# A change to a kernel

A Trainium2 kernel in Tile. Each change is traced through the code before it is run; then its result is given, and at the end why.

## The inputs

From the reference program:

~~~python
D_MODEL = 1024
BATCH = 1
SEQ = 2048
DEPTH = 1
DEC_BATCH = 8
DEC_SEQ = 8
PAST_LEN = 16384
PAGE_SIZE = 128
D_MIX = 2 * D_MODEL
W_POOL = D_MIX // 2
W_LRU = D_MIX - W_POOL
POOL_WINDOWS = (2, 4, 8, 16)
N_POOL_GROUPS = 4
POOL_GROUP = W_POOL // N_POOL_GROUPS
POOL_BUF = 15
LRU_HEADS = 8
LRU_HEAD_DIM = W_LRU // LRU_HEADS
CONV_WIDTH = 4
CONV_BUF = CONV_WIDTH - 1
LRU_C = 8.0
NORM_EPS = 1e-6
D_IN = 2 * W_POOL + 2 * W_LRU
kernel_name = "hymba_pool_rglru_decoder_step"
_drawn_inputs = setup_inputs
def setup_inputs(seed: int = 0) -> dict:
    key = jax.random.key(seed)
    ks = jax.random.split(key, 20)
    f32 = jnp.float32
    a0 = jax.random.uniform(ks[15], (DEPTH, W_LRU), f32, 0.9, 0.999)
    a_base = a0 ** (1.0 / LRU_C)
    return {
        "x_prompt": jax.random.normal(ks[0], (BATCH, SEQ, D_MODEL), f32),
        "x_sample": jax.random.normal(ks[1], (DEC_BATCH, DEC_SEQ, D_MODEL), f32),
        "state_pool": jax.random.normal(ks[2], (DEPTH, DEC_BATCH, POOL_BUF, W_POOL), f32),
        "state_conv": jax.random.normal(ks[3], (DEPTH, DEC_BATCH, CONV_BUF, W_LRU), f32),
        "state_lru": 0.5 * jax.random.normal(ks[4], (DEPTH, DEC_BATCH, W_LRU), f32),
        "norm_pre": 1.0 + 0.1 * jax.random.normal(ks[5], (DEPTH, D_MODEL), f32),
        "norm_post": 1.0 + 0.1 * jax.random.normal(ks[6], (DEPTH, D_MODEL), f32),
        "w_in": jax.random.normal(ks[7], (DEPTH, D_MODEL, D_IN), f32) * D_MODEL ** -0.5,
        "pool_w": jax.random.normal(ks[8], (DEPTH, N_POOL_GROUPS, POOL_GROUP, POOL_GROUP), f32) * POOL_GROUP ** -0.5,
        "pool_scale": 1.0 + 0.1 * jax.random.normal(ks[9], (DEPTH, W_POOL), f32),
        "conv_w": jax.random.normal(ks[10], (DEPTH, CONV_WIDTH, W_LRU), f32) * CONV_WIDTH ** -0.5,
        "conv_b": 0.02 * jax.random.normal(ks[11], (DEPTH, W_LRU), f32),
        "lru_wa": jax.random.normal(ks[12], (DEPTH, LRU_HEADS, LRU_HEAD_DIM, LRU_HEAD_DIM), f32) * LRU_HEAD_DIM ** -0.5,
        "lru_ba": 0.02 * jax.random.normal(ks[13], (DEPTH, W_LRU), f32),
        "lru_wx": jax.random.normal(ks[14], (DEPTH, LRU_HEADS, LRU_HEAD_DIM, LRU_HEAD_DIM), f32) * LRU_HEAD_DIM ** -0.5,
        "lru_bx": 0.02 * jax.random.normal(ks[16], (DEPTH, W_LRU), f32),
        "lru_lam": jnp.log(a_base) - jnp.log1p(-a_base),
        "w_out": jax.random.normal(ks[17], (DEPTH, D_MIX, D_MODEL), f32) * D_MIX ** -0.5,
    }
def setup_inputs(seed=0):
    import zlib
    import numpy as np
    out = dict(_drawn_inputs(seed))
    spreads = {}
    factors = {'lru_ba': 8.0, 'lru_bx': 7.673}
    for name, (base, spread) in spreads.items():
        noise = np.random.default_rng([zlib.crc32(name.encode()), seed]).standard_normal(out[name].shape)
        drawn = base * np.exp(spread * noise) if base else spread * noise
        out[name] = __import__('jax').numpy.asarray(drawn.astype(out[name].dtype))
    for name, factor in factors.items():
        out[name] = (out[name] * factor).astype(out[name].dtype)
    return out
~~~

## The kernel

This version passes the check below. Parts that the changes do not touch are left out, as marked.

~~~python
import math
from contextlib import ExitStack
import numpy as np
import concourse.bass as bass
import concourse.tile as tile
from concourse import mybir
from concourse._compat import with_exitstack
F32 = mybir.dt.float32
F32R = mybir.dt.float32r
I32 = mybir.dt.int32
AF = mybir.ActivationFunctionType
ALU = mybir.AluOpType
P = 128
D = 1024
KT = D // P
T_P = 2048
N_S, S_S = 8, 8
T_ALL = T_P + N_S * S_S
CW = 426
CHUNKS = [(s, min(s + CW, T_ALL)) for s in range(0, T_ALL, CW)]
NCH = len(CHUNKS)
LAST = NCH - 1
XO = 16
XR = [(s - (XO if e == T_ALL else 0), e) for s, e in CHUNKS]
assert all(b - a <= CW for a, b in XR)
PW = T_P - CHUNKS[LAST][0]
PB = 15
CB = 3
SP_ST = PB + S_S
SC_ST = CB + S_S
W_LRU_LAST = PW + N_S * SC_ST
TW = max(PB + CW, W_LRU_LAST, 512)
EW = max(PB + CW, PB + PW + N_S * SP_ST, 512)
NG = 4
WINDOWS = (2, 4, 8, 16)
NH = 8
NBLK = 16
EPS = 1e-6
LOG2E = 1.4426950408889634
LN2_HI = 0.693359375
LN2_LO = -2.12194440e-4
ROUND = 12582912.0
PIECE = 512
C_SCALE, C_CW, C_CB, C_BA, C_BX, C_LAM, C_NP = 0, 8, 40, 48, 56, 64, 72
N_PAR = 80
WIN_LATE = (3,)
T3, T1, T2, T4 = range(4)
# ... lines 48 to 56 stand in the diff
    tc: tile.TileContext,
    xt: bass.AP,
    x: bass.AP,
    w_in: bass.AP,
    w_pt: bass.AP,
    pool_w: bass.AP,
    lru_w: bass.AP,
    w_out: bass.AP,
    par: bass.AP,
    norm_post: bass.AP,
    st_pool: bass.AP,
    st_conv: bass.AP,
    st_lru: bass.AP,
    y: bass.AP,
    o_pool: bass.AP,
    o_conv: bass.AP,
    o_lru: bass.AP,
):
    nc = tc.nc
    sb = ctx.enter_context(tc.tile_pool(name="sb", bufs=1))
    ps = ctx.enter_context(tc.tile_pool(name="ps", bufs=4, space=bass.MemoryType.PSUM))
    def t_tile(name, dtype=F32):
        return sb.tile([P, TW], dtype, tag="t", bufs=T_BUFS, name=name)
    def e_tile(name):
        return sb.tile([P, EW], F32, tag="e", bufs=E_BUFS, name=name)
    def raw_tile(name):
        return sb.tile([P, 512], F32, tag="raw", bufs=RAW_BUFS, name=name)
    def half_tile(name, dtype=F32R):
        return sb.tile([P, 2, 4 * P], dtype, tag="whl", bufs=8, name=name)
    def z_psum(name):
        return ps.tile([P, 512], F32, tag="z", bufs=4, name=name)
    def s_psum(name):
        return ps.tile([P, 512], F32, tag="s", bufs=4, name=name)
    def split(hi, lo, src, hi_eng, lo_eng):
        if hi_eng is nc.scalar:
            hi_eng.copy(out=hi, in_=src)
        else:
            hi_eng.tensor_copy(out=hi, in_=src)
        lo_eng.tensor_tensor(out=lo, in0=src, in1=hi.bitcast(F32), op=ALU.subtract)
    nc.scalar.preload_act_table_set("natural_log_exp_and_others")
    parT = sb.tile([P, N_PAR], F32, name="parT")
    def col(base, i):
        return parT[:, base + i:base + i + 1]
    ones = sb.tile([P, P], F32, name="ones")
    nc.vector.memset(ones, 1.0)
    epsT = sb.tile([P, 2], F32, name="epsT")
# ... lines 103 to 108 stand in the diff
    lam4 = sb.tile([P, NH], F32, name="lam4")
    def softplus4():
        lam = parT[:, C_LAM:C_LAM + NH]
        V = nc.vector
        s8 = sb.tile([P, 6, NH], F32, name="s8")
        n8 = sb.tile([P, NH], I32, name="n8")
        z, n, r, q, e, m = (s8[:, i, :] for i in range(6))
        V.tensor_scalar(out=m, in0=lam, scalar1=-1.0, scalar2=0.0, op0=ALU.mult, op1=ALU.max)
        V.scalar_tensor_tensor(out=z, in0=lam, scalar=-1.0, in1=lam, op0=ALU.mult, op1=ALU.max)
        V.tensor_scalar(out=n, in0=z, scalar1=LOG2E, scalar2=126.0, op0=ALU.mult, op1=ALU.min)
        V.tensor_scalar(out=n, in0=n, scalar1=ROUND, scalar2=-ROUND, op0=ALU.add, op1=ALU.add)
        V.scalar_tensor_tensor(out=r, in0=n, scalar=LN2_HI, in1=z, op0=ALU.mult, op1=ALU.subtract)
        V.scalar_tensor_tensor(out=r, in0=n, scalar=LN2_LO, in1=r, op0=ALU.mult, op1=ALU.add)
        V.tensor_scalar(out=r, in0=r, scalar1=-1.0, scalar2=None, op0=ALU.max)
        V.tensor_scalar(out=q, in0=r, scalar1=1.0 / math.factorial(8), scalar2=None, op0=ALU.mult)
        for i in range(7, 0, -1):
            V.scalar_tensor_tensor(out=q, in0=q, scalar=1.0 / math.factorial(i), in1=r, op0=ALU.add, op1=ALU.mult)
        V.tensor_scalar(out=n, in0=n, scalar1=-1.0, scalar2=127.0, op0=ALU.mult, op1=ALU.add)
        V.tensor_copy(out=n8, in_=n)
        V.tensor_scalar(out=n8, in0=n8, scalar1=23, scalar2=None, op0=ALU.logical_shift_left)
        V.scalar_tensor_tensor(out=e, in0=q, scalar=1.0, in1=n8.bitcast(F32), op0=ALU.add, op1=ALU.mult)
        V.tensor_scalar(out=q, in0=e, scalar1=2.0, scalar2=None, op0=ALU.add)
        V.reciprocal(out=q, in_=q)
        V.tensor_tensor(out=e, in0=e, in1=q, op=ALU.mult)
        V.tensor_tensor(out=r, in0=e, in1=e, op=ALU.mult)
        V.tensor_scalar(out=q, in0=r, scalar1=1.0 / 15, scalar2=None, op0=ALU.mult)
        for i in range(6, 0, -1):
            V.scalar_tensor_tensor(out=q, in0=q, scalar=1.0 / (2 * i + 1), in1=r, op0=ALU.add, op1=ALU.mult)
        V.scalar_tensor_tensor(out=q, in0=q, scalar=1.0, in1=e, op0=ALU.add, op1=ALU.mult)
        V.scalar_tensor_tensor(out=q, in0=q, scalar=2.0, in1=m, op0=ALU.mult, op1=ALU.add)
        V.tensor_scalar(out=lam4, in0=q, scalar1=4.0, scalar2=None, op0=ALU.mult)
    mixed = tc.dram_tile([P, NBLK, T_ALL], F32, name="mixed")
    def load_w(blk):
        t = []
        for h in range(2):
            r = raw_tile(f"wr{blk}_{h}")
            nc.sync.dma_start(out=r, in_=w_in[blk, :, 512 * h:512 * (h + 1)])
            t.append(half_tile(f"w{blk}_{h}"))
            split(t[h][:, 0, :], t[h][:, 1, :], r, nc.scalar, nc.gpsimd)
        return t
    def load_small(src, n, name):
        r = raw_tile(name + "r")
        nc.sync.dma_start(out=r[:, :n], in_=src)
        return split_small(r, n, name)
    def split_small(r, n, name):
        t = sb.tile([P, 2, 512], F32R, tag="sw", bufs=1, name=name)
        split(t[:, 0, :n], t[:, 1, :n], r[:, :n], nc.scalar, nc.gpsimd)
        return t
    wtd = tc.dram_tile([P, 4, KT, PIECE], F32, name="wtd")
    s2d = tc.dram_tile([P, N_PAIR, 2, PIECE], F32, name="s2d")
    def tp_tile(name):
        return sb.tile([P, 512], F32, tag="tp", bufs=4, name=name)
    def half_slot(name, dtype):
        return sb.tile([P, KT * CW], dtype, tag="xn", bufs=2 * NCH, name=name)
    xn = [None] * NCH
    xraw = [None] * NCH
    def load_x(c, k0, k1):
        lo, hi = XR[c]
        W = hi - lo
        if xraw[c] is None:
            xraw[c] = half_slot(f"xr{c}", F32)
        dst = xraw[c][:, k0 * W:k1 * W].rearrange("p (k t) -> p k t", t=W)
        return nc.sync.dma_start(out=dst, in_=xt[:, k0:k1, lo:hi])
    def x_part(c, k):
        lo, hi = XR[c]
        W = hi - lo
        if xraw[c] is not None:
            return xraw[c][:, k * W:(k + 1) * W]
# ... lines 177 to 197 stand in the diff
        los = []
        def lo():
            if los:
                p, src = los.pop(0)
                lo_part(c, p, src, lo_engs[p.start // W * len(lo_engs) // KT])
        for k in range(KT):
            src = x_part(c, k)
            last = nc.vector.scalar_tensor_tensor(
                out=src, in0=src, scalar=col(C_NP, k), in1=r, op0=ALU.mult, op1=ALU.mult)
            n = 1 if xraw[c] is None or (c == 1 and k < 2) else 2
            if n == 1 or k % 2:
                k0 = k + 1 - n
                if n == 2:
# ... lines 211 to 218 stand in the diff
        return last
    def lo_part(c, p, src, eng):
        eng.tensor_tensor(out=xn[c][1][:, p], in0=src, in1=xn[c][0][:, p].bitcast(F32), op=ALU.subtract)
    def w_k(w, k):
        if len(w) == 2:
            return (w[k // 4][:, i, (k % 4) * P:(k % 4 + 1) * P] for i in range(2))
        o = k % 2 * 256 + w[4] * P
        return (w[k // 2][:, i, o:o + P] for i in range(2))
    def z_k(out, w, c, k, ext=False):
        W = XR[c][1] - XR[c][0]
        o = 0 if ext or c < LAST else XO
        wh, wl = w_k(w, k)
        xh, xl = (xn[c][i][:, k * W + o:(k + 1) * W] for i in range(2))
        nc.tensor.matmul(out, lhsT=wh, rhs=xh, start=(k == 0), stop=False)
        nc.tensor.matmul(out, lhsT=wh, rhs=xl, start=False, stop=False)
        nc.tensor.matmul(out, lhsT=wl, rhs=xh, start=False, stop=(k == KT - 1))
    def z_matmul(w, c, name, ext=False):
        lo, hi = XR[c] if ext else CHUNKS[c]
        out = z_psum(name)[:, :hi - lo]
        for k in range(KT):
            z_k(out, w, c, k, ext)
        return out
    def mm3(out, terms):
        n = len(terms)
        for i, (wh, wl, ah, al) in enumerate(terms):
            nc.tensor.matmul(out, lhsT=wh, rhs=ah, start=(i == 0), stop=False)
            nc.tensor.matmul(out, lhsT=wh, rhs=al, start=False, stop=False)
            nc.tensor.matmul(out, lhsT=wl, rhs=ah, start=False, stop=(i == n - 1))
    def seq8(ap, base, stride, off, n):
        return ap[:, base:base + N_S * stride].rearrange("p (s t) -> p s t", t=stride)[:, :, off:off + n]
    def hist_tile(name):
        return sb.tile([P, 16], F32, tag="hist", bufs=4, name=name)
    def pool_evac(blk, j, c, Z, hist, rs):
        E = e_tile(f"e{blk}_{c}")
        W = CHUNKS[c][1] - CHUNKS[c][0]
# ... lines 254 to 257 left out
        if rs is not None:
            nc.vector.tensor_tensor(out=E[:, PB:PB + W], in0=Z, in1=rs, op=ALU.mult)
        elif c < LAST:
            nc.scalar.copy(out=E[:, PB:PB + W], in_=Z)
        else:
            if hist is None:
                nc.scalar.copy(out=E[:, 0:PB + PW], in_=Z[:, XO - PB:XO + PW])
                Z = Z[:, XO:]
            else:
                nc.scalar.copy(out=E[:, PB:PB + PW], in_=Z[:, :PW])
            nc.scalar.copy(
# ... lines 269 to 271 left out
            sp = sb.tile([P, N_S, PB], F32, tag="sp", bufs=2, name=f"sp{blk}")
# ... lines 273 to 275 left out
        if c < (LAST if blk < 2 else LAST - 1):
            nh = hist_tile(f"hp{blk}_{c}")
            nc.gpsimd.tensor_copy(out=nh[:, :PB], in_=E[:, CW:CW + PB])
        return E, nh
    def pool_window(blk, g, c, E):
        w = WINDOWS[g]
        L = PB + CW if c < LAST else PB + PW + N_S * SP_ST
        src, sh = E, 1
        cur = None
        while sh < w:
            dst = (t_tile if g == 0 and c < LAST else e_tile)(f"s{blk}_{c}_{sh}")
            last = 2 * sh == w
            first = PB if last else 2 * sh - 1
            nc.vector.tensor_tensor(
                out=dst[:, first:L], in0=src[:, first:L], in1=src[:, first - sh:L - sh], op=ALU.add
# ... lines 291 to 293 left out
        d = t_tile(f"d{blk}_{c}")
        W = CHUNKS[c][1] - CHUNKS[c][0]
        if c < LAST:
            nc.vector.scalar_tensor_tensor(
                out=d[:, :W], in0=S[:, PB:PB + W], scalar=1.0 / w, in1=E[:, PB:PB + W],
                op0=ALU.mult, op1=ALU.subtract)
        else:
# ... lines 301 to 303 left out
            nc.vector.scalar_tensor_tensor(
                out=d[:, PW:W].rearrange("p (s t) -> p s t", t=S_S),
                in0=seq8(S, PB + PW, SP_ST, PB, S_S), scalar=1.0 / w,
                in1=seq8(E, PB + PW, SP_ST, PB, S_S), op0=ALU.mult, op1=ALU.subtract)
            op = sb.tile([P, N_S + 1, PB], F32, tag="op", bufs=1, name=f"op{blk}")
# ... lines 309 to 311 left out
        if c == 0:
            f = t_tile(f"df{blk}")
            nc.vector.tensor_tensor(out=f[:, :w - 1], in0=S[:, PB:PB + w - 1], in1=rcnt[:, :w - 1], op=ALU.mult)
            nc.vector.tensor_tensor(out=d[:, :w - 1], in0=f[:, :w - 1], in1=E[:, PB:PB + w - 1], op=ALU.subtract)
        if g and c < LAST:
            return d[:, :W]
        dh = t_tile(f"dh{blk}_{c}", F32R)
        dl = t_tile(f"dl{blk}_{c}", F32R)
        split(dh[:, :W], dl[:, :W], d[:, :W], nc.scalar, nc.gpsimd)
        return dh[:, :W], dl[:, :W]
    stores = []
    def pool_mm(g, c, ds, sgs, pw):
        Ys = []
        for j in range(2):
            Y = s_psum(f"y{2 * g + j}_{c}")[:, :CHUNKS[c][1] - CHUNKS[c][0]]
# ... lines 327 to 329 left out
            Ys.append(Y)
        return Ys
    def pool_out(g, c, sgs, Ys):
        lo, hi = CHUNKS[c]
        for j in range(2):
# ... lines 335 to 337 left out
            stores.append(nc.sync.dma_start(out=mixed[:, blk, lo:hi], in_=sgs[j]))
    def load_pw(g):
        return load_small(pool_w[g], 512, f"pw{g}")
    def fold_load(g, q):
        r = raw_tile(f"wt{g}_{q}")
        nc.sync.dma_start(out=r, in_=w_pt[g, q])
        h = sb.tile([P, EW], F32R, tag="e", bufs=E_BUFS, name=f"wth{g}_{q}")[:, :512]
        l = sb.tile([P, 512], F32R, tag="raw", bufs=RAW_BUFS, name=f"wtl{g}_{q}")
        split(h, l, r, nc.scalar, nc.gpsimd)
        return h, l
    def fold_mm(g, q, hr, pw):
        F = s_psum(f"f{g}_{q}")
# ... lines 350 to 358 left out
    def w_combos():
        for k in range(KT):
            r = {}
            for i, j in ((0, 0), (1, 1), (0, 1), (1, 0)):
                r[i, j] = tp_tile(f"wo{k}_{i}{j}")
# ... lines 364 to 381 left out
    def pool_direct(g, c, ds, sgs):
        lo, hi = CHUNKS[c]
        for j in range(2):
# ... lines 385 to 387 left out
            stores.append(nc.sync.dma_start(out=mixed[:, blk, lo:hi], in_=sgs[j]))
    def pool_tail(g, c, ds, sgs, pw):
        pool_out(g, c, sgs, pool_mm(g, c, ds, sgs, pw))
    def conv_stage(b, c, U, hist):
        W = CHUNKS[c][1] - CHUNKS[c][0]
        E = e_tile(f"u{b}_{c}")
        n = W if c < LAST else W_LRU_LAST
        if c < LAST:
            nc.scalar.copy(out=E[:, CB:CB + W], in_=U)
        else:
            nc.scalar.copy(out=E[:, CB:CB + PW], in_=U[:, :PW])
            nc.scalar.copy(
# ... lines 400 to 406 left out
        if c == LAST:
            nc.gpsimd.tensor_copy(out=seq8(E, CB + PW, SC_ST, 0, CB), in_=stc[:, b])
        xs = e_tile(f"xs{b}_{c}")[:, :n]
        nc.scalar.activation(
            out=xs, in_=U if c < LAST else E[:, CB:CB + n], func=AF.Identity,
            scale=col(C_CW + 8 * CB, b), bias=col(C_CB, b))
        for k in range(CB):
            nc.vector.scalar_tensor_tensor(
                out=xs, in0=E[:, k:k + n], scalar=col(C_CW + 8 * k, b), in1=xs, op0=ALU.mult, op1=ALU.add)
        nh = None
        if c < LAST:
            nh = hist_tile(f"hu{b}_{c}")
            nc.gpsimd.tensor_copy(out=nh[:, :CB], in_=E[:, CW:CW + CB])
# ... lines 420 to 424 left out
    def conv_split(b, c, xs):
        n = xs.shape[-1]
        xh = t_tile(f"xh{b}_{c}", F32R)[:, :n]
        xl = t_tile(f"xl{b}_{c}", F32R)[:, :n]
        split(xh, xl, xs, nc.scalar, nc.gpsimd)
        return xh, xl
    def gate_matmuls(b, c, xh, xl):
        lw = lws[:, :, 256 * (b % 2):256 * (b % 2) + 256]
        n = xh.shape[-1]
        R = s_psum(f"r{b}_{c}")[:, :n]
        I = s_psum(f"i{b}_{c}")[:, :n]
        mm3(R, [(lw[:, 0, 0:P], lw[:, 1, 0:P], xh, xl)])
        mm3(I, [(lw[:, 0, P:2 * P], lw[:, 1, P:2 * P], xh, xl)])
        return R, I
    def lru_gates(b, c, xs, R, I):
        n = xs.shape[-1]
        rv = half_tile(f"rv{b}_{c}", F32)
        r, v = rv[:, 0, :n], rv[:, 1, :n]
        gi = t_tile(f"tg{b}_{c}")[:, :n]
        nc.scalar.activation(out=r, in_=R, func=AF.Sigmoid, bias=col(C_BA, b))
        nc.scalar.activation(out=gi, in_=I, func=AF.Sigmoid, bias=col(C_BX, b))
        nc.scalar.activation(out=r, in_=r, func=AF.Tanh, scale=lam4[:, b:b + 1])
        nc.scalar.activation(out=v, in_=r, func=AF.Identity, bias=ones[:, 0:1])
        nc.gpsimd.tensor_tensor(out=gi, in0=gi, in1=xs, op=ALU.mult)
        return r, gi, v
    def lru_scan(b, c, r, gi, v, prev_h):
# ... lines 451 to 454 left out
        nc.scalar.activation(out=v, in_=v, func=AF.Identity, scale=2.0, bias=neg1)
        if c == LAST:
# ... lines 457 to 459 left out
        nc.vector.tensor_tensor_scan(
            out=h, data0=v, data1=gi, initial=0.0 if c == 0 else prev_h, op0=ALU.mult, op1=ALU.add)
        nh = None
        if c < LAST:
            nh = hist_tile(f"hh{b}_{c}")[:, 0:1]
            nc.gpsimd.tensor_copy(out=nh, in_=h[:, CW - 1:CW])
        return h, nh
    def lru_out(b, c, h, sg):
        lo, hi = CHUNKS[c]
        W = hi - lo
        if c < LAST:
            nc.gpsimd.tensor_tensor(out=sg, in0=sg, in1=h, op=ALU.mult)
        else:
            nc.gpsimd.tensor_copy(out=ol[:, b, 0:1], in_=h[:, PW - 1:PW])
            nc.gpsimd.tensor_copy(
                out=ol[:, b, 1:].rearrange("p (s t) -> p s t", t=1), in_=seq8(h, PW, SC_ST, SC_ST - 1, 1))
            nc.gpsimd.tensor_tensor(out=sg[:, :PW], in0=sg[:, :PW], in1=h[:, :PW], op=ALU.mult)
            s3 = sg[:, PW:W].rearrange("p (s t) -> p s t", t=S_S)
            nc.gpsimd.tensor_tensor(out=s3, in0=s3, in1=seq8(h, PW, SC_ST, CB, S_S), op=ALU.mult)
    def lru_store(s):
        b, c = STEPS[s]
        lo, hi = CHUNKS[c]
        nc.sync.dma_start(out=mixed[:, 8 + b, lo:hi], in_=S[s]["sg"])
    V, G, A = nc.vector, nc.gpsimd, nc.scalar
    WST = {0: 0, 1: 1, 8: 2}
    wst = half_slot("wst", F32)
    w9r = [raw_tile(f"w9r{h}") for h in range(2)]
    wt = {b: [half_tile(f"w{b}_{h}") for h in range(2)] for b in (0, 1, 8, 9)}
    wA, wB = wt[0] + wt[1], wt[8] + wt[9]
    def stage_w(b, h0, h1):
        o = 1024 * WST[b]
        nc.sync.dma_start(out=wst[:, o + 512 * h0:o + 512 * h1], in_=w_in[b, :, 512 * h0:512 * h1])
    def w_src(b, h):
        return wst[:, 1024 * WST[b] + 512 * h:1024 * WST[b] + 512 * (h + 1)] if b in WST else w9r[h]
    def w_hi(b, h, eng):
        (eng.copy if eng is A else eng.tensor_copy)(out=wt[b][h][:, 0, :], in_=w_src(b, h))
    def w_lo(b, h, eng):
        eng.tensor_tensor(out=wt[b][h][:, 1, :], in0=w_src(b, h), in1=wt[b][h][:, 0, :].bitcast(F32), op=ALU.subtract)
    xg = [None] * KT
    def x_g(k):
        xg[k] = t_tile(f"x0g{k}")[:, :CW]
        V.tensor_scalar(out=xg[k], in0=x_part(0, k), scalar1=col(C_NP, k), scalar2=None, op0=ALU.mult)
    def x_hi(k):
        A.copy(out=xn[0][0][:, k * CW:(k + 1) * CW], in_=xg[k])
# ... lines 504 to 519 stand in the diff
    with tc.manual_schedule():
        stage_w(0, 0, 1)
        load_x(0, 0, 1)
        nc.sync.dma_start(out=parT, in_=par)
        load_x(0, 1, 2)
        stage_w(1, 0, 1)
        load_x(0, 2, 4)
        stage_w(0, 1, 2)
        load_x(0, 4, 6)
# ... lines 529 to 539 stand in the diff
        w_hi(0, 0, A)
        w_lo(0, 0, V)
        x_g(0)
        x_hi(0)
        x_g(1)
# ... lines 545 to 551 stand in the diff
        x_hi(2)
        x_g(3)
        x_hi(3)
        x_lo(2, V)
# ... lines 556 to 562 stand in the diff
        x_hi(5)
        x_lo(4, V)
        x_g(6)
        x_hi(6)
        x_lo(5, G)
        w_hi(1, 1, V)
# ... lines 569 to 600 stand in the diff
            if k < KT:
# ... lines 602 to 634 stand in the diff
            V.tensor_tensor(out=sg, in0=Z0[2 + j], in1=r0, op=ALU.mult)
            sgs0.append(sg)
        for j in range(2):
            ds0.append(pool_window(j, 0, 0, Es[j]))
# ... lines 639 to 652 stand in the diff
            W = CHUNKS[c][1] - CHUNKS[c][0]
            Z = [z_psum(f"v{j}_{c}")[:, :W] for j in range(2)]
            E, ds, sgs = [None, None], [], []
            def evac(j):
                E[j], prev[j] = pool_evac(j, j, c, Z[j], prev[j], None)
            def gate(j):
                Zg = z_psum(f"g{j}_{c}")[:, :W]
                for k in range(KT):
# ... lines 661 to 672 stand in the diff
            if c == 1:
# ... lines 674 to 696 stand in the diff
                    z_k(Z[1], wt[1], c, k)
                evac(1)
            Ys = pool_mm(*pend)
# ... lines 700 to 706 stand in the diff
                ds.append(pool_window(len(ds), 0, c, E[len(ds)]))
            pool_out(0, c - 1, pend[3], Ys)
            if c == LAST:
                Ys = pool_mm(0, c, ds, sgs, pw0)
                pw = load_pw(1)
# ... lines 712 to 719 stand in the diff
                silus()
                fold_mm(1, 0, hr[0], pw)
                pool_out(0, c, sgs, Ys)
            pend = (0, c, ds, sgs, pw0)
    for q in range(1, 4):
        fold_q(1, q, pw)
    for j in range(2):
        load_in(wB[2 * j:2 * j + 2], 10 + j)
    combos = w_combos()
    for g in range(1, NG):
        prevE = [None, None]
        for c in range(NCH):
            with tc.issue_after(stores[-1].ins):
                for _ in range(3):
                    next(combos, None)
            W = CHUNKS[c][1] - CHUNKS[c][0]
            ds, sgs = [], []
            def values():
                for j in range(2):
                    blk = 2 * g + j
                    Z = z_matmul(wA[2 * j:2 * j + 2] if c == LAST else wA + [j], c, f"v{blk}_{c}", c == LAST)
                    if c == LAST and g + 1 == NG:
                        wv.append(load_w(16 + 8 * j))
                    E, prevE[j] = pool_evac(blk, j, c, Z, prevE[j], None)
                    ds.append(pool_window(blk, g, c, E))
            def gate_blocks():
                for j in range(2):
                    blk = 2 * g + j
                    Z = z_matmul(wB[2 * j:2 * j + 2], c, f"g{blk}_{c}")
                    if c == LAST and g + 1 < NG:
                        load_in(wB[2 * j:2 * j + 2], blk + 10)
                    sg = t_tile(f"sg{blk}_{c}")[:, :W]
                    nc.scalar.activation(out=sg, in_=Z, func=AF.Silu)
                    sgs.append(sg)
# ... lines 754 to 760 left out
            else:
                wv = []
                values()
                if c == LAST - 1:
# ... lines 765 to 767 left out
            if c < LAST:
# ... lines 769 to 771 left out
    late = sb.tile([P, LATE], F32, tag="late", bufs=1, name="late")
# ... lines 773 to 779 left out
    with tc.issue_after(last.ins):
        softplus4()
    TILES = [(s, min(s + P, T_ALL)) for s in range(0, T_ALL, P)]
    SHORT = len(TILES) - 1
    def w_job(blk, h, box):
# ... lines 785 to 788 left out
        def work(r, lo_eng):
            t = half_tile(f"w{blk}_{h}")
            box.setdefault(blk, []).append(t)
# ... lines 792 to 804 left out
    for b in range(NH):
        js = [[], [], [], [], []]
        if b == 0:
            js[0].append(gate_w_job(0))
        if b + 1 < NH:
            js[0].append(gate_w_job(b + 1))
            js[1].append(w_job(17 + b, 0, w_box))
            js[2].append(w_job(17 + b, 1, w_box))
# ... lines 813 to 820 left out
    def region(r, k, i):
        p = r * KT + k
        if p // PER_SLOT not in wslots:
            wslots[p // PER_SLOT] = half_slot(f"ws{p // PER_SLOT}", F32R)
# ... lines 825 to 840 left out
    def load_region(r, j, k0, k1, lo_eng=None):
        for k in range(k0, k1):
            w_split(r, k, w_load(j, k), lo_eng)
    def acc(i):
        while len(acc_t) <= i:
            j = len(acc_t)
            if j < 2 * ACC_SLOT:
                if j % ACC_SLOT == 0:
                    acc_slot[0] = half_slot(f"ac{j}", F32)
                o = j % ACC_SLOT * PIECE
                acc_t.append(acc_slot[0][:, o:o + PIECE])
            else:
                acc_t.append(t_tile(f"ac{j}")[:, :PIECE])
        return acc_t[i]
    ACC_SLOT = KT * CW // PIECE
    acc_slot = [None]
    def stage(name, e):
        return (raw_tile, tp_tile)[e](name)
    def load_a(i, q, e):
        lo, hi = TILES[i]
        r = stage(f"a{i}_{q}_{e}", e)
        b0 = 8 * q + 4 * e
        nc.sync.dma_start(out=r.rearrange("p (b t) -> p b t", t=P), in_=mixed[:, b0:b0 + 4, lo:hi])
        return r
    def fg_tile(name, dtype=F32R):
        return sb.tile([P, 2, 512], dtype, tag="fg", bufs=1, name=name)
# ... lines 867 to 870 left out
    def tt(out, a, b, op=ALU.subtract, eng=None):
        (eng or nc.vector).tensor_tensor(out=out, in0=a, in1=b, op=op)
    def product(bank, a, r, start, stop, c0=0, c1=PIECE):
        for k in range(KT):
# ... lines 875 to 879 left out
            nc.tensor.matmul(out, lhsT=al, rhs=wh, start=False, stop=stop and k == KT - 1)
    def product_short(bank, a, r):
        for k in range(KT):
            ah = a[k // 4][:, (k % 4) * P:(k % 4 + 1) * P]
            for i in range(2):
                nc.tensor.matmul(bank, lhsT=ah, rhs=region(r, k, i), start=(k == 0 and i == 0),
                                 stop=(k == KT - 1 and i == 1))
    A = {}
# ... lines 888 to 890 left out
    def new_bank(name):
        n_bank[0] += 1
        return (z_psum, s_psum)[n_bank[0] % 2](name)
    def load_11(g):
        raws["a", g] = [load_a(2 * g, 0, e) for e in range(2)]
    def prep_11(g, tile_fn=None):
        A["p1", g] = [split_a(f"a11_{g}_{e}", raws["a", g][e], None, tile_fn if e == 0 else None) for e in range(2)]
    def load_s3(g):
        raws["b", g] = [[load_a(2 * g + i, 0, e) for i in range(2)] for e in range(2)]
    def prep_s3(g):
        A["p7", g] = []
        for e in range(2):
            r11, r21 = raws["b", g][e]
            tt(r21, r11, r21)
            A["p7", g].append(split_a(f"s3_{g}_{e}", r21))
    def p1_mm(g):
        bank["a", g] = new_bank(f"p1_{g}")
        product(bank["a", g], A["p1", g], 0, True, True)
    def p1_out(g):
        nc.scalar.copy(out=acc(g), in_=bank["a", g])
# ... lines 911 to 913 left out
    def p7(g):
        b = new_bank(f"p7_{g}")
        product(b, A["p7", g], 1, True, True)
        tt(acc(N_PAIR + g), b, acc(g), ALU.add)
    def short_a(q):
        lo, hi = TILES[SHORT]
        n = hi - lo
        ts = []
        for e in range(2):
            t = t_tile(f"as{q}_{e}", F32R)[:, :PIECE]
            ts.append(t)
            r = stage(f"as{q}_{e}", e).rearrange("p (b t) -> p b t", t=P)[:, :, :n]
            b0 = 8 * q + 4 * e
            nc.sync.dma_start(out=r, in_=mixed[:, b0:b0 + 4, lo:hi])
# ... lines 928 to 934 left out
    def prep_s2(g):
        A["p6", g] = []
        for e in range(2):
            x1, y1, z1 = (rr[key, g][e] for key in "xyz")
            tt(y1, y1, z1, ALU.add)
            tt(x1, y1, x1)
            A["p6", g].append(split_a(f"s2_{g}_{e}", x1))
            nc.sync.dma_start(out=s2d[:, g, e, :], in_=x1)
    def prep_22(g):
        A["p4", g] = [split_a(f"a22_{g}_{e}", rr["z", g][e]) for e in range(2)]
    def prep_s1(g):
        A["p5", g] = [split_a(f"s1_{g}_{e}", rr["y", g][e]) for e in range(2)]
    def p6(g):
        b = new_bank(f"p6_{g}")
        product(b, A["p6", g], 2, True, True)
        tt(acc(2 * N_PAIR + g % 2), b, acc(g), ALU.add)
        tt(acc(N_PAIR + g), b, acc(N_PAIR + g), ALU.add)
    def p4(g):
        b = bank["c", g] = new_bank(f"p4_{g}")
        product(b, A["p4", g], 1, True, True)
        tt(acc(2 * N_PAIR + 2 + g % 2), b, acc(N_PAIR + g), ALU.add)
    def stats(i, n=P):
        return sb.tile([P, 8], F32, tag="st", bufs=3, name=f"st{i}")[:n]
    def load_res(i):
        lo, hi = TILES[i]
        xs = []
        for h in range(2):
            xr = e_tile(f"xr{i}_{h}")[:hi - lo, :PIECE]
            nc.sync.dma_start(out=xr, in_=x[lo:hi, h * PIECE:(h + 1) * PIECE])
            xs.append(xr)
        return xs
    def square(o, junk, st, g):
        nc.scalar.activation(out=junk, in_=o, func=AF.Square, accum_out=st[:, g:g + 1])
    def rsqrt_cols(st, n_sq):
        V = nc.vector
        ms, r, u = st[:, 5:6], st[:, 6:7], st[:, 7:8]
        V.tensor_scalar(out=ms, in0=st[:, 0:1], scalar1=1.0 / D, scalar2=EPS, op0=ALU.mult, op1=ALU.add)
        for g in range(1, n_sq):
            V.scalar_tensor_tensor(out=ms, in0=st[:, g:g + 1], scalar=1.0 / D, in1=ms, op0=ALU.mult, op1=ALU.add)
        nc.scalar.activation(out=r, in_=ms, func=AF.Sqrt)
        V.tensor_scalar(out=u, in0=ms, scalar1=-0.5, scalar2=None, op0=ALU.mult)
        V.reciprocal(out=r, in_=r)
        V.tensor_scalar(out=u, in0=u, scalar1=r, scalar2=r, op0=ALU.mult, op1=ALU.mult)
        V.tensor_scalar(out=r, in0=u, scalar1=1.5, scalar2=r, op0=ALU.add, op1=ALU.mult)
        return r
    def finish(i, os, r, xs):
        lo, hi = TILES[i]
        n = hi - lo
        add_eng = nc.vector if i == 2 * N_PAIR - 4 else nc.gpsimd
        for h in range(2):
            nc.vector.scalar_tensor_tensor(
                out=os[h], in0=os[h], scalar=r, in1=gp[:n, h * PIECE:(h + 1) * PIECE], op0=ALU.mult, op1=ALU.mult)
            tt(xs[h], os[h], xs[h], ALU.add, add_eng)
            nc.sync.dma_start(out=y[lo:hi, h * PIECE:(h + 1) * PIECE], in_=xs[h])
    def p5(g):
        b = new_bank(f"p5_{g}")
        product(b, A["p5", g], 0, True, True)
# ... lines 992 to 994 left out
        u2, c21, c22 = (acc(2 * N_PAIR + j) for j in (g % 2, 2 + g % 2, 4))
        u3 = acc(N_PAIR + g)
        square(c21, bank["c", g], st, 0)
        tt(c22, b, u3, ALU.add)
        tt(u3, b, u2, ALU.add)
        square(c22, b, st, 1)
        finish(i, [c21, c22], rsqrt_cols(st, 2), xs)
    def load_4(g):
        rr["w", g] = [load_a(2 * g, 1, e) for e in range(2)]
        rr["s", g] = []
        for e in range(2):
            r = stage(f"s2r{g}_{e}", e)
            nc.sync.dma_start(out=r, in_=s2d[:, g, e, :])
            rr["s", g].append(r)
    def prep_12(g):
        A["p2", g] = [split_a(f"a12_{g}_{e}", rr["w", g][e]) for e in range(2)]
    def prep_s4(g):
        A["p3", g] = []
        for e in range(2):
            s2 = rr["s", g][e]
            tt(s2, rr["w", g][e], s2)
            A["p3", g].append(split_a(f"s4_{g}_{e}", s2))
    R21, R22 = 2, 1
    def p2(g):
        b = bank["d", g] = new_bank(f"p2_{g}")
        product(b, A["p2", g], R21, True, True)
        tt(acc(g), b, acc(g), ALU.add)
    def p3(g):
        b = bank["e", g] = new_bank(f"p3_{g}")
        product(b, A["p3", g], R22, True, True)
# ... lines 1025 to 1027 left out
        c11, c12 = acc(g), acc(N_PAIR + g)
        square(c11, bank["d", g], st, 0)
        tt(c12, b, c12, ALU.add)
        square(c12, b, st, 1)
        finish(i, [c11, c12], rsqrt_cols(st, 2), xs)
    def p3_last(g):
        V = nc.vector
        i = 2 * g
        lo, hi = TILES[i]
# ... lines 1037 to 1040 left out
        c11, c12 = acc(g), acc(N_PAIR + g)
        square(c11, bank["d", g], st, 0)
# ... lines 1043 to 1047 left out
        for h, a in enumerate(halves):
            product(bs[h], A["p3", g], R22, True, True, a.start, a.stop)
        for h, a in enumerate(halves):
            tt(c12[:, a], bs[h][:, a], c12[:, a], ALU.add)
            square(c12[:, a], bs[h][:, a], st, 1 + h)
            if h == 0:
                gain(1, a, c12[:, a])
        ms = rsqrt_cols
        r = rsqrt_cols(st, 3)
        gain(1, halves[1], c12[:, halves[1]])
        for h in range(2):
            V.scalar_tensor_tensor(out=ys[h], in0=ys[h], scalar=r, in1=xs[h], op0=ALU.mult, op1=ALU.add)
            nc.sync.dma_start(out=y[lo:hi, h * PIECE:(h + 1) * PIECE], in_=ys[h])
    S_ = {}
    def short_1():
# ... lines 1063 to 1065 left out
        nc.scalar.copy(out=S_["fg"][:, 0, :], in_=b)
    def short_2():
# ... lines 1068 to 1070 left out
        tt(g, b, f, ALU.add)
    def short_3(h):
# ... lines 1073 to 1075 left out
        tt(f, b, f, ALU.add)
    def short_out():
        lo, hi = TILES[SHORT]
        n = hi - lo
# ... lines 1080 to 1082 left out
        for h in range(2):
# ... lines 1084 to 1086 left out
            tt(f[:n, :], f[:n, :], dn[:n, :], ALU.add)
            square(f[:n, :], dn[:n, :], st, h)
            os.append(f[:n, :])
        finish(SHORT, os, rsqrt_cols(st, 2), xs)
    early_w = {1: (0, 1, 2), 2: (3, 4), 3: (5, 6), 4: (7,)}
    held = []
    def early(c, part):
        if part == 0:
            held[:] = [(k, w_load("b11", k)) for k in early_w.get(c, ())]
# ... lines 1096 to 1113 left out
    def gate_sg(s):
        b, c = STEPS[s]
        W = CHUNKS[c][1] - CHUNKS[c][0]
        sg = t_tile(f"lsg{b}_{c}")[:, :W]
        nc.scalar.activation(out=sg, in_=S[s]["G"], func=AF.Sigmoid)
        S[s]["sg"] = sg
    def gate_sg_mul(s):
        nc.vector.tensor_tensor(out=S[s]["sg"], in0=S[s]["sg"], in1=S[s]["G"], op=ALU.mult)
# ... lines 1122 to 1124 left out
    def gates(s):
        b, c = STEPS[s]
        t = S[s]
        R, I = gate_matmuls(b, c, *t["x"])
        t["rgv"] = lru_gates(b, c, t["xs"], R, I)
    lws = None
    V, G = nc.vector, nc.gpsimd
# ... lines 1132 to 1134 left out
    with tc.manual_schedule():
        for s, (b, c) in enumerate(STEPS):
# ... lines 1137 to 1143 left out
            if s == 0:
                pool_tail(*pend)
                lws = sb.tile([P, 2, 512], F32R, tag="sw", bufs=1, name="lws")
# ... lines 1147 to 1164 left out
            t["G"] = z_matmul(w_box[24 + b], c, f"lg{b}_{c}")
# ... lines 1166 to 1213 left out
    gp = sb.tile([P, D], F32, tag="sw", bufs=1, name="gp")
# ... lines 1215 to 1235 left out
    tail.append(("p3", N_PAIR - 1))
# ... lines 1237 to 1242 left out
    for i, (n, g) in enumerate(order):
        while n_prep < len(preps) and n_prep - i < 3:
# ... lines 1245 to 1275 left out
T_BUFS = 9
RAW_BUFS = 4
E_BUFS = 4
_OUTS = [
    ((T_ALL, D), "float32"),
# ... lines 1281 to 1284 left out
def _lay_out(inp):
    f = {k: np.asarray(v) for k, v in inp.items()}
    x = np.concatenate([f["x_prompt"].reshape(T_P, D), f["x_sample"].reshape(N_S * S_S, D)], axis=0)
    xt = x.T.reshape(KT, P, T_ALL).transpose(1, 0, 2)
    w_in = f["w_in"][0].reshape(KT, P, 32, P).transpose(2, 1, 0, 3).reshape(32, P, KT * P)
    w_pt = f["w_in"][0][:, :D].T.reshape(NG, 2, P, 4, 256).transpose(0, 3, 2, 1, 4).reshape(NG, 4, P, 512)
# ... lines 1291 to 1297 left out
    norm_post = np.broadcast_to(f["norm_post"][0], (P, D))
# ... lines 1299 to 1303 left out
def kernel(**inputs):
# ... lines 1305 to 1309 left out
    for name, a in _lay_out(inputs).items():
        a = np.ascontiguousarray(a)
        arrays[f"in_{name}"] = a
        args.append(nc.dram_tensor(f"in_{name}", a.shape, mybir.dt.from_np(a.dtype), kind="ExternalInput").ap())
    for i, (shape, dtype) in enumerate(_OUTS):
        args.append(nc.dram_tensor(f"out_{i}", shape, mybir.dt.from_np(np.dtype(dtype)), kind="ExternalOutput").ap())
# ... lines 1316 to 1319 left out
    y_p = y[:T_P].reshape(1, T_P, D)
    y_s = y[T_P:].reshape(N_S, S_S, D)
    op = op.transpose(2, 3, 0, 1).reshape(N_S + 1, PB, D)
    oc = oc.reshape(P, NH, N_S + 1, CB).transpose(2, 3, 1, 0).reshape(N_S + 1, CB, D)
    ol = ol.transpose(2, 1, 0).reshape(N_S + 1, D)
# ... lines 1325 to 1327 left out
~~~

## The check

Each version is built for the chip and then run in the instruction-level simulator with its race detector on. The run must end, and the outputs must be finite and agree with the reference within bounds. A version can fail by a data race, a semaphore race, a deadlock, NaN or inf, wrong values, a read of memory that it has not written, or a refusal by the build. The simulator fills memory that was never written with NaN and refuses most reads of bytes that still belong to an earlier tile. Tile gives a tile its slot at its first write; tiles of one tag take their slots in the order in which the code first writes them, while other ready work may be reordered; a deadlock over slots is found when the kernel is built.

## Change 1, to the kernel above

~~~diff
--- before.py
+++ after.py
@@ -48,9 +48,9 @@
 PER_SLOT = KT * CW // (2 * PIECE)
 N_PAIR = T_P // (2 * P)
 LATE = 544
-MS0_AT = 9
-MS1_AT = 5
-MS_AT = 7
+R01_AT = 3
+R_AT = 7
+N_TT = (T_ALL + P - 1) // P
 @with_exitstack
 def hymba_kernel(
     ctx: ExitStack,
@@ -103,6 +103,10 @@
     nc.vector.memset(epsT[:, 0:1], EPS)
     nc.vector.memset(epsT[:, 1:2], -1.0)
     epsT, neg1 = epsT[:, 0:1], epsT[:, 1:2]
+    ident = sb.tile([P, P], F32, name="ident")
+    nc.gpsimd.memset(ident, 1.0)
+    nc.gpsimd.affine_select(out=ident, in_=ident, pattern=[[-1, P]], compare_op=ALU.is_equal, fill=0.0,
+                            base=0, channel_multiplier=1)
     rcnt = sb.tile([P, PB], F32, name="rcnt")
     for i in range(PB):
         nc.gpsimd.memset(rcnt[:, i:i + 1], 1.0 / (i + 1))
@@ -177,21 +181,36 @@
         t = raw_tile(f"x{c}_{k}")[:, :W]
         nc.sync.dma_start(out=t, in_=xt[:, k, lo:hi])
         return t
-    def mean_sq(c, acc):
-        ms = s_psum(f"ms{c}")[:, :XR[c][1] - XR[c][0]]
-        nc.tensor.matmul(ms, lhsT=ones, rhs=acc, start=True, stop=True)
-        return ms
-    def rsqrt_table(ms, r, preload=True):
-        if preload:
-            nc.scalar.preload_act_table_set("natural_log_exp_and_others")
-        nc.scalar.activation(out=r, in_=ms, func=AF.Ln, scale=1.0 / D, bias=epsT)
+    tok = sb.tile([P, 3, N_TT], F32, name="tok")
+    tok_box = {}
+    def load_tok(i, slot):
+        lo, hi = i * P, min((i + 1) * P, T_ALL)
+        t = tok_box[i] = slot[:hi - lo, i % 3 * D:(i % 3 + 1) * D]
+        nc.sync.dma_start(out=t, in_=x[lo:hi, :])
+    def tok_square(i):
+        t = tok_box[i]
+        nc.scalar.activation(out=t, in_=t, func=AF.Square, accum_out=tok[:t.shape[0], 0, i:i + 1])
+    def tok_rsqrt(i0, i1):
+        V = nc.vector
+        ms, u, r = (tok[:, i, i0:i1] for i in range(3))
+        V.tensor_scalar(out=ms, in0=ms, scalar1=1.0 / D, scalar2=EPS, op0=ALU.mult, op1=ALU.add)
+        nc.scalar.activation(out=r, in_=ms, func=AF.Ln)
         nc.scalar.activation(out=r, in_=r, func=AF.Exp, scale=-0.5)
-    def rsqrt_newton(acc, ms, r):
-        V = nc.vector
-        V.scalar_tensor_tensor(out=acc, in0=ms, scalar=D * EPS, in1=r, op0=ALU.add, op1=ALU.mult)
-        V.scalar_tensor_tensor(out=acc, in0=acc, scalar=-0.5 / D, in1=r, op0=ALU.mult, op1=ALU.mult)
-        V.scalar_tensor_tensor(out=r, in0=acc, scalar=1.5, in1=r, op0=ALU.add, op1=ALU.mult)
-    def normalise(c, r, lo_engs, squares={}):
+        V.tensor_tensor(out=u, in0=ms, in1=r, op=ALU.mult)
+        V.scalar_tensor_tensor(out=u, in0=u, scalar=-0.5, in1=r, op0=ALU.mult, op1=ALU.mult)
+        V.scalar_tensor_tensor(out=r, in0=u, scalar=1.5, in1=r, op0=ALU.add, op1=ALU.mult)
+    def r_rows(c):
+        lo, hi = XR[c]
+        dg = tp_tile(f"dg{c}")
+        R = s_psum(f"r{c}")[:, :hi - lo]
+        for i in range(lo // P, (hi - 1) // P + 1):
+            n = min(P, T_ALL - i * P)
+            a, b = max(lo, i * P), min(hi, i * P + n)
+            nc.scalar.activation(out=dg[:n, a - lo:b - lo], in_=ident[:n, a - i * P:b - i * P], func=AF.Copy,
+                                 scale=tok[:n, 2, i:i + 1])
+            nc.tensor.matmul(R[:, a - lo:b - lo], lhsT=ones[:n, :], rhs=dg[:n, a - lo:b - lo], start=True, stop=True)
+        return R
+    def normalise(c, r, lo_engs):
         W = XR[c][1] - XR[c][0]
         if xn[c] is None:
             xn[c] = half_slot(f"xh{c}", F32R), half_slot(f"xl{c}", F32R)
@@ -211,8 +230,6 @@
                     src = xraw[c][:, k0 * W:(k + 1) * W]
                 p = slice(k0 * W, (k + 1) * W)
                 nc.scalar.copy(out=xn[c][0][:, p], in_=src)
-                for j in squares.get(k, ()):
-                    parts.append(square_part(j))
                 lo()
                 los.append((p, src))
         lo()
@@ -504,16 +521,8 @@
     def x_lo(k, eng):
         p = slice(k * CW, (k + 1) * CW)
         eng.tensor_tensor(out=xn[0][1][:, p], in0=xg[k], in1=xn[0][0][:, p].bitcast(F32), op=ALU.subtract)
-    sqt = {}
-    def square(c, k0, k1):
-        A.activation(out=sqt[c][:, k0 * CW:k1 * CW], in_=xraw[c][:, k0 * CW:k1 * CW], func=AF.Square)
-    def fold(c, eng, acc, ns):
-        W = XR[c][1] - XR[c][0]
-        for n in ns:
-            eng.tensor_tensor(out=sqt[c][:, 0:n * W] if n > 1 else acc, in0=sqt[c][:, 0:n * W],
-                              in1=sqt[c][:, n * W:2 * n * W], op=ALU.add)
     xn[0] = half_slot("xh0", F32R), half_slot("xl0", F32R)
-    sqt[0] = half_slot("sq0", F32)
+    slots = [half_slot(f"tok{i}", F32) for i in range(3)]
     r0 = sb.tile([P, LATE], F32, tag="late", bufs=1, name="r0")[:, :CW]
     Z0 = [z_psum(n)[:, :CW] for n in ("v0_0", "v1_0", "g0_0", "g1_0")]
     prevE0, ds0 = [None, None], []
@@ -529,11 +538,15 @@
         stage_w(1, 1, 2)
         load_x(0, 6, 8)
         stage_w(8, 0, 2)
+        for i in range(4):
+            load_tok(i, slots[i // 3])
         load_x(1, 0, 4)
+        for i in range(4, 6):
+            load_tok(i, slots[1])
         load_x(1, 4, 8)
+        load_tok(6, slots[2])
         for h in range(2):
             nc.sync.dma_start(out=w9r[h], in_=w_in[9, :, 512 * h:512 * (h + 1)])
-        sqt[1] = half_slot("sq1", F32)
         pw0r = raw_tile("pw0r")
         nc.sync.dma_start(out=pw0r, in_=pool_w[0])
         load_x(2, 0, 8)
@@ -545,7 +558,6 @@
         x_hi(1)
         x_lo(0, V)
         x_lo(1, G)
-        square(0, 0, 2)
         w_hi(1, 0, V)
         w_lo(1, 0, G)
         x_g(2)
@@ -556,7 +568,6 @@
         w_hi(0, 1, A)
         x_lo(3, G)
         w_lo(0, 1, V)
-        square(0, 2, 4)
         x_g(4)
         x_hi(4)
         x_g(5)
@@ -569,32 +580,18 @@
         w_lo(1, 1, G)
         x_g(7)
         x_hi(7)
-        square(0, 4, 6)
         x_lo(6, V)
         x_lo(7, V)
-        square(0, 6, 8)
-        acc0 = t_tile("xa0")[:, :CW]
-        acc1 = t_tile("xa1")[:, :CW]
-        fold(0, V, acc0, (4, 2, 1))
         w_hi(8, 0, A)
         w_lo(8, 0, G)
-        square(1, 0, 4)
-        square(1, 4, 8)
-        half = 2 * CW
-        for eng, o in ((G, 0), (V, half)):
-            eng.tensor_tensor(out=sqt[1][:, o:o + half], in0=sqt[1][:, o:o + half],
-                              in1=sqt[1][:, 2 * half + o:3 * half + o], op=ALU.add)
-        fold(1, V, acc1, (2, 1))
+        for i in range(3):
+            tok_square(i)
         w_hi(8, 1, A)
         w_lo(8, 1, G)
-        def squares(c):
-            sqt[c] = half_slot(f"sq{c}", F32)
-            square(c, 0, 4)
-            square(c, 4, 8)
-        def square_part(k):
-            t = x_part(LAST, k)
-            A.activation(out=t, in_=t, func=AF.Square)
-            return t
+        for i in range(3, 7):
+            tok_square(i)
+        for i in range(7, 9):
+            load_tok(i, slots[2])
         load_x(3, 0, KT)
         lag = 3
         for k in range(KT + lag):
@@ -602,33 +599,28 @@
                 z_k(Z0[0], wt[0], 0, k)
             if k >= lag:
                 z_k(Z0[1], wt[1], 0, k - lag)
-            if k == MS0_AT:
-                ms0 = mean_sq(0, acc0)
-        rsqrt_table(ms0, r0, False)
-        rsqrt_newton(acc0, ms0, r0)
+        for i in range(9, 12):
+            load_tok(i, slots[0])
+        tok_rsqrt(0, 7)
         for k in range(KT):
             z_k(Z0[2], wt[8], 0, k)
-            if k == MS1_AT:
-                ms1 = mean_sq(1, acc1)
         for h in range(2):
             w_hi(9, h, A)
             w_lo(9, h, G)
-        r1 = t_tile("xr1")[:, :CW]
-        rsqrt_table(ms1, r1, False)
+        for k in range(KT):
+            if k == R01_AT:
+                R0, r1 = r_rows(0), r_rows(1)
+                A.copy(out=r0, in_=R0)
+            z_k(Z0[3], wt[9], 0, k)
         Es, sgs0 = [], []
         for j in range(2):
             E, prevE0[j] = pool_evac(j, j, 0, Z0[j], None, r0)
             Es.append(E)
-        rsqrt_newton(acc1, ms1, r1)
-        for k in range(KT):
-            z_k(Z0[3], wt[9], 0, k)
-        squares(2)
-        def sums(c, eng):
-            acc = t_tile(f"xa{c}")[:, :XR[c][1] - XR[c][0]]
-            fold(c, eng, acc, (4, 2, 1))
-            return acc
-        accs = {2: sums(2, G)}
         normalise(1, r1, [V])
+        for i in range(7, 12):
+            tok_square(i)
+        for i in range(12, 17):
+            load_tok(i, slots[1 + (i >= 15)])
         pw0 = split_small(pw0r, 512, "pw0")
         for j in range(2):
             sg = t_tile(f"sg{j}_0")[:, :CW]
@@ -639,14 +631,6 @@
         pend = (0, 0, ds0, sgs0, pw0)
         todo_silu = [(sg, sg) for sg in sgs0]
         prev = prevE0
-        parts = []
-        SQUARES = {3: (0, 1), 5: (2, 3)}
-        def add_parts():
-            if LAST not in accs:
-                accs[LAST] = t_tile(f"xa{LAST}")[:, :XR[LAST][1] - XR[LAST][0]]
-                G.tensor_tensor(out=accs[LAST], in0=parts.pop(0), in1=parts.pop(0), op=ALU.add)
-            while parts:
-                G.tensor_tensor(out=accs[LAST], in0=accs[LAST], in1=parts.pop(0), op=ALU.add)
         LO_ENGS = {2: [V], 3: [V, G, V, G], 4: [V, G]}
         for c in range(1, NCH):
             n = c + 1 if c < LAST else None
@@ -661,12 +645,6 @@
                     z_k(Zg, wt[8 + j], c, k)
                 sgs.append(t_tile(f"sg{j}_{c}")[:, :W])
                 return sgs[j], Zg
-            def rsqrt():
-                ms = mean_sq(n, accs[n])
-                r = t_tile(f"xr{n}")[:, :XR[n][1] - XR[n][0]]
-                rsqrt_table(ms, r, c == 1)
-                rsqrt_newton(accs[n], ms, r)
-                return r
             def silus():
                 for sg, Zg in todo_silu:
                     A.activation(out=sg, in_=Zg, func=AF.Silu)
@@ -674,23 +652,21 @@
                 for k in range(KT):
                     for j in range(2):
                         z_k(Z[j], wt[j], c, k)
-                r = rsqrt()
+                tok_rsqrt(7, 10)
+                r = r_rows(n)
                 for j in range(2):
                     evac(j)
-                squares(3)
-                accs[3] = sums(3, G)
+                for i in range(12, 17):
+                    tok_square(i)
+                tok_rsqrt(10, 17)
                 Zg = [gate(0)]
             else:
                 for k in range(KT):
                     z_k(Z[0], wt[0], c, k)
-                    if k == MS_AT and n:
-                        r = rsqrt()
+                    if k == R_AT and n:
+                        r = r_rows(n)
                 evac(0)
                 silus()
-                if c == 2:
-                    add_parts()
-                    parts = [square_part(k) for k in range(4, KT)]
-                    add_parts()
                 if n and c not in WIN_LATE:
                     ds.append(pool_window(0, 0, c, E[0]))
                 for k in range(KT):
@@ -700,7 +676,7 @@
             if c > 1:
                 Zg = [gate(0)]
             if n:
-                last = normalise(n, r, LO_ENGS[n], SQUARES if c == 1 else {})
+                last = normalise(n, r, LO_ENGS[n])
             if c == 1:
                 silus()
             while len(ds) < 2:
@@ -712,8 +688,6 @@
                 hr = [fold_load(1, 0)]
             Zg.append(gate(1))
             todo_silu = Zg
-            if c < LAST - 1:
-                nc.scalar.preload_act_table_set("natural_log_exp_and_others")
             if c == 2:
                 normalise(0, r0, [G])
             if c == LAST:
~~~

### Trace

1. The diff, hunk by hunk.
 - Constants: `MS0_AT`, `MS1_AT`, `MS_AT` go; `R01_AT = 3`, `R_AT = 7`, `N_TT = 17` come in.
 - `ident` [128,128] F32, built on GpSimd.
 - `mean_sq`, `rsqrt_table`, `rsqrt_newton` go. `tok` [128,3,17], `load_tok`, `tok_square`, `tok_rsqrt` and `r_rows` (tag "tp", PSUM tag "s") come in.
 - `normalise` loses `squares`.
 - `sqt`, `square`, `fold` go; `slots` takes three `half_slot` tiles, tag "xn", instead of `sq0`.
 - Sync queue: `load_tok` 0 to 6 among the x loads; `sq1` goes.
 - Prologue: `square` and `fold` calls go; `tok_square` 0 to 6, `load_tok` 7 to 11 and `tok_rsqrt(0, 7)` come in, and `r_rows` for chunks 0 and 1 inside the `Z0[3]` loop.
 - After `normalise(1, r1, [V])`: `tok_square` 7 to 11 and `load_tok` 12 to 16.
 - Chunk loop: `rsqrt()` becomes `r_rows(n)`; at c = 1, `tok_rsqrt(7, 10)`, squares 12 to 16, `tok_rsqrt(10, 17)`. The parts for `LAST` and two table preloads go.

2. Token tile indices. T_ALL = 2112, so tiles 0 to 15 have 128 rows and tile 16 has rows 2048 to 2111, 64 of them. A slot has KT * CW = 3408 columns and three token rows need 3072, so they fit. Tiles 0 to 2 go to `slots[0]`, 3 to 5 to `slots[1]`, 6 to 8 to `slots[2]`. Then 9 to 11 return to `slots[0]`, 12 to 14 to `slots[1]`, and 15 and 16 to `slots[2]` at columns 0 and 1024. Each reload follows the square of what it replaces: `load_tok(9)` comes after `tok_square(0)`. The sequence of data is sound.

3. `r_rows` ranges. Chunk 0 is 0 to 426, tiles 0 to 3. Chunk 1 is 426 to 852, tiles 3 to 6. Both lie in `tok_rsqrt(0, 7)`. Chunk 2 is 852 to 1278, tiles 6 to 9, covered by `tok_rsqrt(7, 10)`. Chunk 3 needs 9 to 13, and chunk 4 (1688 to 2112) needs 13 to 16, covered by `tok_rsqrt(10, 17)`. For tile 3 in chunk 1, a = 426, b = 512, giving `dg[:, 0:86]` and `ident[:, 42:128]`. A matmul with `ones` sums each column, so the scale of the one nonzero row lands on every partition. The arithmetic is right.

4. Do the repeated `start=True` matmuls in one bank harm each other? The Trainium skill's PSUM page says the flag clears written-bits over the bank and leaves the data; the pieces have disjoint columns and none accumulates afterwards. The `Z0[3]` group uses a tag "z" bank, so its bits stay. `r1` stays in PSUM as `in1`, while `in0=src` is in SBUF, so one tensor input comes from PSUM. Legal for VectorE.

5. Is every byte of `tok` written before it is read? `tok_square(16)` writes `tok[:t.shape[0], 0, 16:17]`, with shape[0] = 64. `tok_rsqrt(10, 17)` then takes `ms = tok[:, 0, 10:17]` on all 128 partitions. Partitions 64 to 127 of column 16 have no printed writer; no memset of `tok` stands in the diff. That reads never-written memory at c = 1. `r_rows` itself takes only `[:n]`, so the values would not reach y, but the read itself would be caught. This is a fault if execution gets there.

6. Tag "xn" has `bufs=2 * NCH`, which is 10. Can the three token tiles fit beside the rest? First writes in code order:
 - 1 `wst`, by `stage_w(0, 0, 1)`
 - 2 `xr0`, by `load_x(0, 0, 1)`
 - 3 `tok0`, by `load_tok(0)`
 - 4 `tok1`, by `load_tok(3)`
 - 5 `xr1`
 - 6 `tok2`, by `load_tok(6)`
 - 7 `xr2`
 - 8 `xh0`, by `x_hi(0)`
 - 9 `xl0`, by `x_lo(0, V)`
 - 10 `xr3`, by `load_x(3, 0, KT)`
 - 11 `xh1` and 12 `xl1`, in `normalise(1, r1, [V])`.

7. Which of the ten are free at `normalise(1)`? `wst` has its last reader in `w_lo(8, 1, G)`, earlier, so `xh1` gets its slot. `xr0` is read again by `normalise(0, r0, [G])` at c = 2, through `x_part(0, k)`. `xh0` and `xl0` are chunk 0's operands throughout. `xr1` is being read in this very call. `xr2` and `xr3` await `normalise(2)` and `normalise(3)`. `tok0` is read by `tok_square(9)` to `tok_square(11)`, and these stand after `normalise(1)`. `tok1` and `tok2` last until squares 12 to 16 at c = 1. So nine tiles stay live and `xh1` makes ten; `xl1` would be the eleventh.

8. Could the first wanted release, that of `tok0`, still come by itself? In `normalise(1)`: k = 0 gives a VectorE product and a ScalarE copy (n = 1, because c == 1 and k < 2), then `los.append`. k = 1 gives the same, and `lo()` issues the first `lo_part` on VectorE, which first writes `xl1`. It needs a slot. The earliest release needs `tok_square(11)` on ScalarE, and that stands behind the ScalarE copies for k = 3, 5 and 7. The copy at k = 3 needs VectorE's products for k = 2 and 3, which stand behind the waiting `lo_part` on VectorE. ScalarE and VectorE are strict FIFO. The cycle is closed: `lo_part(0)`, then `tok_square(11)`, then the copy at k = 3, then the product at k = 2, then `lo_part(0)`.

9. Does the old count show the difference? There `sq0` and `sq1` had finished at their folds, before `normalise(1)`, and `wst` too. Live were `xr0` to `xr3`, `xh0`, `xl0` and `sq2`, seven, and `xh1` and `xl1` made nine. Now `tok0` to `tok2` are reused across `normalise(1)` and make eleven. Could the scheduler move squares 9 to 11 forward? They sit within `tc.manual_schedule()`, whose name and use point to code order; how strictly it binds is not printed, and that is the residual doubt.

10. Remaining places. `dg` on tag "tp" has four buffers, and each is done once its matmuls are. `ident` is written before `r_rows` through tracked dependencies. `accum_out` into a column of `tok` is the form `square` uses with `st`. The removed preloads take no wait with them. The SBUF total cannot be formed; the additions are about 0.7 KiB per partition.

11. Weighing. The slot cycle on "xn" follows from printed lines and is found when the kernel is built, before any simulation. The unwritten half column of `tok` would be met only in the run, at c = 1. The forecast is a deadlock over slots at the first write of `xl1`; should reordering dissolve it, the read of unwritten `tok` rows would be next.

Verdict before the run: it deadlocks (chance of passing: 3 in 100).

### Result

The version deadlocked.

~~~text
DeadlockException: Deadlock detected!
Tile xl1_341 (needed by I-346, InstTensorTensor from kernel.py::238) is waiting for a slot of tag 'xn' of pool 'sb' (bufs=10); all of that tag's slots are held by tok0_107, tok1_108, tok2_109, xh0_105, xh1_340, xl0_106, xr0_118, xr1_133, xr2_143, xr3_198.
If the tiles on a line above must be live at the same time, raise bufs= for their tag or give some of them another tag.
  line 1290, in kernel: with tile.TileContext(nc, schedule_with_timeline_sim=True) as tc:
~~~

## Trying a fix

Steps 6 to 8 found it: `xl1_341` wants an eleventh "xn" slot, and `tok0_107` is the holder releasable earliest. Squares 7 to 11 must precede `normalise(1, r1, [V])`. Step 5's second fault, unwritten rows 64 to 127 of `tok` column 16, needs a memset.

~~~diff
--- before.py
+++ after.py
@@ -183,4 +183,5 @@
         return t
     tok = sb.tile([P, 3, N_TT], F32, name="tok")
+    nc.vector.memset(tok[:, 0, N_TT - 1:N_TT], 1.0)
     tok_box = {}
     def load_tok(i, slot):
@@ -617,7 +618,7 @@
             E, prevE0[j] = pool_evac(j, j, 0, Z0[j], None, r0)
             Es.append(E)
-        normalise(1, r1, [V])
         for i in range(7, 12):
             tok_square(i)
+        normalise(1, r1, [V])
         for i in range(12, 17):
             load_tok(i, slots[1 + (i >= 15)])
~~~

With square 11 ahead of the ScalarE copies, `tok0` is free before `xl1` is written, and `normalise(1)` runs with exactly ten tiles. At c = 1 squares 12 to 16 release `tok1` and `tok2` before `xh2` and `xl2`; later chunks need at most ten. The memset gives the unused rows a finite value, which `r_rows` never takes. The exact fit and the never-simulated new instructions are the risk; a pass is likely. Chance of passing: 85 in 100.

The patched version passed the check.

The pass confirms that squares 7 to 11 ahead of `normalise(1, r1, [V])` break the slot cycle; the patched version was not run on a chip. It cures the fault and keeps all of the change. On ScalarE the copies of that call now stand behind squares 7 to 11, which wait for their loads. The sentence before the patch that squares 7 to 11 must precede the call is too strict: only squares 9 to 11 read `tok0`, while 7 and 8 read `tok2`, so by the printed lines 7 and 8 need not move to free the slot. No run tested the memset of `tok` column 16 alone, so its need is not proven by a run.

## Why change 1 failed

The deciding rule is Tile's: a slot is given at the first write and held through the last use. That engine queues are strict FIFO, which closes the cycle once the code order is kept, is the Trainium skill's rule for both ScalarE and VectorE. Before the change, `sq0` and `sq1` had their last readers in the folds ahead of `normalise(1, r1, [V])`, so their slots were back before that call wrote its own tiles.

On a chip. The build stops while the instructions are being ordered, so no program exists and nothing reaches a chip.

The trace in hindsight. Steps 6 to 8 decided it, and the message settles step 9's doubt whether squares 9 to 11 might move forward: the order inside `tc.manual_schedule()` held.

Step 3 is false at "tiles 6 to 9, covered by `tok_rsqrt(7, 10)`": that call covers 7 to 9, and tile 6 is covered by `tok_rsqrt(0, 7)`. It is false again for chunk 3, "needs 9 to 13", as covered by `tok_rsqrt(10, 17)`: tile 9 comes from `tok_rsqrt(7, 10)`. All tiles are still covered in time.

Step 5's second fault was never met in a run, since the build stopped first. The patched version closes it with the memset of column 16.

To carry over. When a change keeps tiles of a shared tag live across the first write of another tile of that tag, list the live tiles at that write. If they fill all of the tag's slots, the last use of at least one of them must be able to finish without waiting for that write, directly or through the order of an engine's queue.
